# A change to a kernel

A Trainium2 kernel in raw Bass. Each change is traced through the code before it is run; then its result is given, and at the end why.

## The inputs

From the reference program:

~~~python
D_MODEL = 1024
BATCH = 1
SEQ = 512
DEPTH = 1
MIX_WIDTH = D_MODEL
HEAD_DIM = 64
N_HEADS = (MIX_WIDTH // 2) // HEAD_DIM
N_KV_HEADS = 2
ATTN_WIDTH = N_HEADS * HEAD_DIM
KV_WIDTH = N_KV_HEADS * HEAD_DIM
CONV_CH = MIX_WIDTH - ATTN_WIDTH
CONV_GROUPS = CONV_CH // HEAD_DIM
CONV_W = 31
IN_WIDTH = ATTN_WIDTH + 2 * KV_WIDTH + 2 * CONV_CH
Q_BLOCK = 128
GRID_W = 64
ROPE_THETA = 10000.0
ROPE_AXIS_DIM = HEAD_DIM // 2
N_KEYS = 128
N_EXPERTS = N_KEYS * N_KEYS
PEER_HEADS = 8
PEER_DQ = 256
PEER_TOPK = 16
TOKEN_CHUNK = 128
EPS = 1e-6
NORM_EPS = 1e-6
RWKV_HEAD = 64
RWKV_HEADS = D_MODEL // RWKV_HEAD
RWKV_DIM = RWKV_HEADS * RWKV_HEAD
DECAY_LORA = 64
ICLR_LORA = 64
GATE_LORA = 160
GN_EPS = 64e-5
RWKV_SPLIT = (RWKV_DIM, RWKV_DIM, RWKV_DIM, DECAY_LORA, ICLR_LORA, GATE_LORA)
RWKV_COLS = sum(RWKV_SPLIT)
NSA_HEAD = 64
NSA_HEADS = D_MODEL // NSA_HEAD
NSA_GROUPS = 4
NSA_HPG = NSA_HEADS // NSA_GROUPS
NSA_KV = NSA_GROUPS * NSA_HEAD
CMP_BLOCK = 32
SLC_BLOCK = 64
def setup_inputs(seed=0):
    out = dict(first_inputs(seed))
    for name, value in second_inputs(seed + 1).items():
        if name != "x":
            out[name + "_2"] = value
    return out
def setup_inputs(seed=0):
    import zlib
    import numpy as np
    out = dict(_drawn_inputs(seed))
    spreads = {}
    factors = {'q_norm_g': 7.224,
     'k_norm_g': 7.859,
     'conv_ln_b': 3.293,
     'rwkv_ln_b_2': 3.805,
     'cmp_pos_k_2': 8.0,
     'ffn_conv_b_2': 3.555}
    for name, (base, spread) in spreads.items():
        noise = np.random.default_rng([zlib.crc32(name.encode()), seed]).standard_normal(out[name].shape)
        drawn = base * np.exp(spread * noise) if base else spread * noise
        out[name] = __import__('jax').numpy.asarray(drawn.astype(out[name].dtype))
    for name, factor in factors.items():
        out[name] = (out[name] * factor).astype(out[name].dtype)
    return out
~~~

## The kernel

This version passes the check below. Parts that the changes do not touch are left out, as marked.

~~~python
import math
from contextlib import ExitStack
import numpy as np
import concourse.bass as bass
from concourse import mybir
F32 = mybir.dt.float32
BF16 = mybir.dt.bfloat16
U32 = mybir.dt.uint32
ALU = mybir.AluOpType
ACT = mybir.ActivationFunctionType
AX = mybir.AxisListType.X
P = 128
D = 1024
S = 512
NT = S // P
KD = D // P
# ... lines 17 to 27 left out
PH, TOPK, NKEYS = 8, 16, 128
# ... lines 29 to 68 left out
class Core:
    def __init__(self, nc, dram, ctx):
        self.nc, self.dram, self.ctx = nc, dram, ctx
        self.ps = ctx.enter_context(nc.psum_tensor("banks", [P, 8, 512], F32))
        self.sems = []
        self.kept_sems = []
    def sb(self, name, shape, dt=F32):
        return self.ctx.enter_context(self.nc.sbuf_tensor(name, shape, dt))
    def sem(self, name):
        self.sems.append(self.nc.alloc_semaphore(name))
        return self.sems[-1]
# ... lines 80 to 89 left out
def load_constants(k):
# ... lines 91 to 94 left out
    k.xl = k.sb("act_lo", [P, KD, S], BF16)
    k.room = k.sb("shared_room", [P, KD, S])
# ... lines 97 to 102 stand in the diff
        self.raw, self.hi, self.lo = raw, hi, lo
def new_slot(k, ctx, name):
# ... lines 105 to 107 left out
class First:
    def __init__(self, k, name, run, slot, sem=None):
        sem = sem or k.sem
        self.run, self.slot = run, slot
# ... lines 112 to 116 left out
        self.low_done = sem(f"{name}_first_lo_done")
    def load_quarter(self, sp, q):
        rows = self.quarters[q]
        for a, src in self.run.source(0):
            sp.dma_start(self.slot.raw[:, rows, a:a + src.shape[-1]], src[:, rows]).then_inc(self.landed[q], 16)
    def load(self, sp):
        for q in range(QS):
            self.load_quarter(sp, q)
    def high(self, act, q):
        rows, cols = self.quarters[q], slice(0, self.run.width)
        act.wait_ge(self.landed[q], 16 * len(self.run.source(0)))
        act.copy(self.slot.hi[:, rows, cols], self.slot.raw[:, rows, cols]).then_inc(self.high_done, 1)
# ... lines 129 to 133 left out
class TileNorm:
    def __init__(self, k, ctx, name, gain, banks, xn, first=None):
        def sb(part, shape):
            return ctx.enter_context(k.nc.sbuf_tensor(f"{name}_{part}", shape, F32))
        self.k, self.gain, self.banks, self.xn = k, gain, banks, xn
        self.first = first
        self.row = sb("gain_row", [P, D])
        self.st = sb("stats", [P, 4, NT])
        self.row_landed, self.squares, self.means, self.roots, self.inverted, self.scaled, self.turned, self.high_done, \
            self.low_done = [k.sem(f"{name}_{s}") for s in ("row_landed", "squares", "means", "roots", "inverted", "scaled",
                                                            "turned", "high_done", "low_done")]
    def tile(self, t):
# ... lines 146 to 151 stand in the diff
    def mean(self, dve, t):
        dve.wait_ge(self.squares, t + 1)
        dve.tensor_scalar(self.st[:, 1, t:t + 1], self.st[:, 0, t:t + 1], 1.0 / D, EPS, ALU.mult, ALU.add).then_inc(self.means, 1)
    def root(self, act, t):
        act.wait_ge(self.means, t + 1)
        act.activation(self.st[:, 2, t:t + 1], self.st[:, 1, t:t + 1], ACT.Sqrt).then_inc(self.roots, 1)
    def scale(self, dve, t):
# ... lines 159 to 163 left out
        for h in range(2):
            half = slice(h * 512, (h + 1) * 512)
# ... lines 166 to 177 left out
        bank = self.k.ps[:, self.banks(t, h), :].rearrange("p (c t) -> p c t", t=P)
        return self.k.xh[:, 4 * h:4 * h + 4, toks], self.k.xl[:, 4 * h:4 * h + 4, toks], bank
    def high(self, act, t):
        for h in range(2):
            hi, lo, bank = self.columns(t, h)
            act.wait_ge(self.turned, 2 * t + h + 1)
            act.copy(hi, bank).then_inc(self.high_done, 1)
# ... lines 185 to 189 left out
    def columns_ready(self, pe, d):
        pe.wait_ge(self.low_done, 2 * NT - 1 if d < 4 else 2 * NT)
class BankNorm:
    def __init__(self, k, ctx, name, gain, bank, tmp, junk):
        def sb(part, shape):
            return ctx.enter_context(k.nc.sbuf_tensor(f"{name}_{part}", shape, F32))
        self.k, self.gain, self.bank, self.tmp, self.junk = k, gain, bank, tmp, junk
        self.row = sb("gain_row", [P, D])
        self.st = sb("stats", [P, 6, NT])
        self.row_landed, self.squares, self.summed, self.means, self.roots, self.inverted, self.scaled, self.added = [
# ... lines 200 to 205 stand in the diff
    def mean(self, dve, t):
        st = self.st
# ... lines 208 to 211 left out
    def root(self, act, t):
        act.wait_ge(self.means, t + 1)
        act.activation(self.st[:, 4, t:t + 1], self.st[:, 3, t:t + 1], ACT.Sqrt).then_inc(self.roots, 1)
    def scale_and_add(self, dve, t):
# ... lines 216 to 220 left out
        halves = [slice(h * 512, (h + 1) * 512) for h in range(2)]
        for h, half in enumerate(halves):
# ... lines 223 to 226 left out
        for h, half in enumerate(halves):
            dve.wait_ge(self.scaled, 2 * t + h + 1)
            dve.tensor_tensor(self.k.x[:, t, half], self.tmp[:, t % 2, half], self.k.x[:, t, half], ALU.add
                              ).then_inc(self.added, 1)
class Chunks:
    def __init__(self, count, width, weights_stationary, source, take=None, acts=None, helper=None, helper_waits=None,
                 helper_frees=False, before=None, enter=None, rows=None, sums=None):
        self.count, self.width, self.stationary = count, width, weights_stationary
        self.source, self.take, self.acts = source, take, acts
        self.helper, self.helper_waits, self.helper_frees = helper, helper_waits, helper_frees
        self.before, self.enter = before, enter
# ... lines 238 to 244 stand in the diff
        first = First(k, name, runs[0], slots[0])
    plan = [(r, local) for r in runs for local in range(r.count)]
    total = len(plan)
    taken_by, helped_by = [0], [0]
    for r, _ in plan:
        taken_by.append(taken_by[-1] + (4 if r.take else 0))
        helped_by.append(helped_by[-1] + (4 if r.helper else 0))
    landed = [k.sem(f"{name}_landed{s}") for s in range(2)]
    hi_done, lo_done, ready, helped, taken = [k.sem(f"{name}_{s}") for s in ("hi_done", "lo_done", "bank_ready", "bank_helped",
                                                                             "bank_taken")]
    def weights(c):
        r, local = plan[c]
        slot = slots[c % 2]
        return [part[:, 0:r.rows(local), 0:r.width] for part in (slot.raw, slot.hi, slot.lo)]
    def bank(c, j):
        return ps[:, 4 * (c % 2) + j, :]
# ... lines 261 to 273 left out
    progress = Progress()
    progress.ready, progress.taken, progress.taken_by, progress.total = ready, taken, taken_by, total
    with nc.Block() as block:
# ... lines 277 to 286 left out
        def _(sp):
            def load(c):
                if c >= 2:
                    wait_low(sp, c - 2)
                raw, _, _ = weights(c)
                for a, src in plan[c][0].source(plan[c][1]):
# ... lines 293 to 295 left out
            if own:
                first.load(sp)
            if total > 1:
# ... lines 299 to 316 stand in the diff
        @block.scalar
        def _(act):
            def high(c):
                r, local = plan[c]
                raw, hi, _ = weights(c)
                pieces = len(r.source(local))
                act.wait_ge(landed[c % 2], 16 * pieces_before(c) + 16 * pieces)
# ... lines 324 to 331 stand in the diff
            def help_chunk(c):
                r, local = plan[c]
                if r.helper is None:
                    return
                for j in range(4):
                    act.wait_ge(ready, 4 * c + (j + 1))
                    if r.helper_waits is not None:
                        r.helper_waits(act, progress, c, local, j)
# ... lines 340 to 355 left out
            def low(c):
                raw, hi, lo = weights(c)
                dve.wait_ge(hi_done, c)
                dve.tensor_tensor(lo, raw, hi, ALU.subtract).then_inc(lo_done, 1)
# ... lines 360 to 386 left out
        def _(pe):
# ... lines 388 to 416 left out
            elif own:
                for q, rows in enumerate(first.quarters):
                    pe.wait_ge(first.low_done, q + 1)
                    for j in range(4):
                        m = rows_of_bank(0, j, rows)
                        if q == QS - 1:
                            m.then_inc(ready, 1)
            for c in range(1 if lead is not None or own else 0, total):
# ... lines 425 to 429 left out
class NormBetween:
    def __init__(self, norm):
# ... lines 432 to 437 stand in the diff
            norm.root(act, t)
            norm.high(act, t)
    def vector(self, dve, progress, take):
        norm = self.norm
        for t in range(NT):
            take(t)
# ... lines 444 to 454 left out
class PostBetween:
    def __init__(self, post, norm):
# ... lines 457 to 462 stand in the diff
        for t in range(NT):
# ... lines 464 to 497 stand in the diff
            sp.dma_start(self.k.dram["out"][t * P:(t + 1) * P, :], self.k.x[:, t, :]).then_inc(self.stored, 16)
        sp.wait_ge(self.stored, 16 * NT)
class FirstNorm:
    def __init__(self, k, norm, first):
        self.k, self.norm, self.first = k, norm, first
# ... lines 503 to 508 stand in the diff
            sp.dma_start(k.x[:, t, :], k.dram["x"][t * P:(t + 1) * P, :]).then_inc(self.x_landed[t], 16)
# ... lines 510 to 566 stand in the diff
    def source(local):
        return [(0, view[:, :, bass.ds(local * width + first, width)])]
    return source
NQK = NH + NKV
class MixIn:
    def __init__(self, k, ctx, qkv, ag):
        def sb(name, shape):
            return ctx.enter_context(k.nc.sbuf_tensor(name, shape, F32))
# ... lines 575 to 578 left out
        self.st = sb("qk_stats", [P, 4, NT, NQK])
# ... lines 580 to 587 left out
        self.count = 0
    def load(self, sp):
        sp.dma_start(self.rope[:], self.k.dram["rope"].rearrange("(t p) c -> p t c", p=P)).then_inc(self.loaded, 16)
        sp.dma_start(self.gains[:], self.k.dram["qk_gains"]).then_inc(self.loaded, 16)
    def link(self, dve, ins):
        self.count += 1
        ins.then_inc(self.steps, 1)
        dve.wait_ge(self.steps, self.count)
# ... lines 596 to 607 left out
        qk, st = self.qkv[:, :, 0:NQK * HD], self.st
# ... lines 609 to 616 left out
        t, qkv, st, sq, rope, rot = j, self.qkv, self.st, self.sq, self.rope, self.rot
# ... lines 618 to 625 left out
        for half in range(2):
# ... lines 627 to 642 left out
        def sb(name, shape, dt=F32):
            return stage.enter_context(nc.sbuf_tensor(name, shape, dt))
# ... lines 645 to 710 left out
                def link(ins):
                    mix.link(dve, ins)
# ... lines 713 to 867 left out
class EarlyColumns:
    def __init__(self, k, ctx, rows):
        def sb(name, shape, dt=F32):
            return ctx.enter_context(k.nc.sbuf_tensor(name, shape, dt))
        self.k = k
        self.keys = sb("keys", [P, 2, NKEYS])
        self.iota16 = sb("iota16", [P, TOPK])
# ... lines 875 to 894 left out
    def store(self, sp, i):
        sp.wait_ge(self.ge_done, i + 1)
        sp.dma_start(self.k.dram["early_gelu"][:, i, :], self.ge[:, i % 4, :]).then_inc(self.ge_stored[i % 4], 16)
# ... lines 898 to 903 left out
    def bank(self, i):
        return 4 + i % 4 if i < EARLY_PICKING else 6 + i % 2
# ... lines 906 to 928 left out
    def gelu(self, act, i):
        act.wait_ge(self.h_ready, i + 1)
# ... lines 931 to 936 stand in the diff
    with ExitStack() as stage:
        def sb(name, shape, dt=F32):
            return stage.enter_context(nc.sbuf_tensor(name, shape, dt))
        keys, iota16 = early.keys, early.iota16
        sc = sb("key_scores", [P, 2, NHH, NKEYS])
# ... lines 942 to 954 stand in the diff
        out = sb("picked", [P, 2, 3, PH * TOPK])
        flatf = sb("picked_rows_f", [P, 2, PH * TOPK])
# ... lines 957 to 959 left out
        sc_read = k.sem("keys_read")
# ... lines 961 to 966 left out
        with nc.Block() as block:
# ... lines 968 to 1031 left out
            def _(dve):
# ... lines 1033 to 1043 left out
                count = [0]
                def link(ins):
                    count[0] += 1
                    ins.then_inc(steps, 1)
                    dve.wait_ge(steps, count[0])
# ... lines 1049 to 1079 stand in the diff
                    gate = rows.gates[:] if t == 0 else out[:, slot, 2, :]
                    ins = dve.tensor_tensor(gate.rearrange("p (h k) -> p h k", k=TOPK), ex[:, slot],
                                            tot[:, 1, :].unsqueeze(2).to_broadcast([P, PH, TOPK]), ALU.mult)
                    if t == 0:
                        link(ins)
                        for f in range(2):
                            link(dve.scalar_tensor_tensor(flatf[:, f, :], out[:, slot, f, :], float(NKEYS), out[:, slot, 1 - f, :],
# ... lines 1087 to 1092 stand in the diff
    def __init__(self, k, ctx):
        def sb(name, shape, dt=F32):
            return ctx.enter_context(k.nc.sbuf_tensor(name, shape, dt))
# ... lines 1096 to 1100 left out
        self.first = sb("first_tile_normed", [P, D])
# ... lines 1102 to 1131 left out
        first = stage.enter_context(nc.sbuf_tensor("one_hot_first", [P, 2, NB // TI, NKEYS, TI], BF16))
# ... lines 1133 to 1137 left out
        halves = k.sem("picked_as_16")
# ... lines 1139 to 1145 left out
        stored = [k.sem(f"piece_stored{s}") for s in range(2)]
# ... lines 1147 to 1153 left out
                def store(c):
                    sp.wait_ge(kept, QUADS * c + QUADS)
                    sp.dma_start(k.dram["gates"][c], tab[:, c % 2]).then_inc(stored[c % 2], 16)
# ... lines 1157 to 1232 left out
    at0, end, out = d * DT, (d + 1) * DT, []
# ... lines 1234 to 1236 left out
        at0 = stop
# ... lines 1238 to 1243 left out
        def sb(name, shape, dt=F32):
            return stage.enter_context(nc.sbuf_tensor(name, shape, dt))
# ... lines 1246 to 1278 left out
        added = k.sem("gathered_row_added")
# ... lines 1280 to 1452 left out
class AfterExperts:
    def __init__(self, k, ctx, norm, first, xn):
        def sb(name, shape):
            return ctx.enter_context(k.nc.sbuf_tensor(name, shape, F32))
        self.k, self.norm, self.first, self.junk = k, norm, first, xn
        self.acc = sb("expert_sums", [P, KD, DT])
        self.row = sb("final_gain_row", [P, D])
        self.st = sb("final_stats", [P, 4, NT])
        self.row_landed, self.by_act, self.by_dve, self.turned, self.added, self.squares, self.means, self.roots, \
            self.inverted, self.scaled = [k.sem(f"final_{s}") for s in (
# ... lines 1463 to 1476 stand in the diff
            half = slice(h * 512, (h + 1) * 512)
            dve.wait_ge(self.turned, n + 1)
            dve.tensor_tensor(self.k.x[:, t, half], self.k.ps[:, SUM_BANKS[n], :], self.k.x[:, t, half], ALU.add
                              ).then_inc(self.added, 1)
    def square(self, act, t):
        if t >= 1:
            act.wait_ge(self.added, 2 * t)
        act.activation(self.junk[:, t, :], self.k.x[:, t, :], ACT.Square, accum_out=self.st[:, 0, t:t + 1]
                       ).then_inc(self.squares, 1)
    def mean(self, dve, t):
        dve.wait_ge(self.squares, t + 1)
        dve.tensor_scalar(self.st[:, 1, t:t + 1], self.st[:, 0, t:t + 1], 1.0 / D, EPS, ALU.mult, ALU.add).then_inc(self.means, 1)
    def root(self, act, t):
        act.wait_ge(self.means, t + 1)
        act.activation(self.st[:, 2, t:t + 1], self.st[:, 1, t:t + 1], ACT.Sqrt).then_inc(self.roots, 1)
    def scale(self, dve, t):
# ... lines 1493 to 1498 left out
    def square_scaled(self, act, t):
        act.wait_ge(self.scaled, t + 1)
# ... lines 1501 to 1506 stand in the diff
        self.root(act, 0)
# ... lines 1508 to 1557 stand in the diff
        norm = self.norm
        for n in range(2 * (NT - 1)):
# ... lines 1560 to 1562 left out
            for c in range(4):
                last = pe.transpose(self.k.ps[:, SUM_BANKS[n], c * P:(c + 1) * P],
# ... lines 1565 to 1576 stand in the diff
    return 4 + 2 * (t % 2) + h
def tail_banks(t, h):
    return 2 * t + h
class GateParts:
    RAW = 3
    def __init__(self, k, ctx, count):
        def sb(name, shape, dt=F32):
            return ctx.enter_context(k.nc.sbuf_tensor(name, shape, dt))
        self.k, self.count = k, count
        self.raw = sb("gate_parts_raw", [P, self.RAW, KD, P])
        self.parts = sb("gate_parts", [P, 2, 2, KD, P], BF16)
        self.landed = [k.sem(f"gate_parts_landed{n}") for n in range(self.RAW)]
        self.stored = [k.sem(f"gate_parts_stored{n}") for n in range(2)]
# ... lines 1590 to 1596 stand in the diff
        c, half = divmod(p, 2)
        first = RW_COLS + NSA_COLS + half * D + c * P
        sp.dma_start(self.raw[:, p % self.RAW], self.w_in[:, :, first:first + P]).then_inc(self.landed[p % self.RAW], 16)
    def high(self, act, p):
        act.wait_ge(self.landed[p % self.RAW], 16 * (p // self.RAW + 1))
        if p >= 2:
            act.wait_ge(self.stored[p % 2], 16 * (p // 2))
        act.copy(self.parts[:, p % 2, 0], self.raw[:, p % self.RAW]).then_inc(self.w_high, 1)
    def low(self, pool, p):
        pool.wait_ge(self.w_high, p + 1)
        pool.tensor_tensor(self.parts[:, p % 2, 1], self.raw[:, p % self.RAW], self.parts[:, p % 2, 0],
                           ALU.subtract).then_inc(self.w_low, 1)
# ... lines 1609 to 1614 stand in the diff
def block_one(k):
    nc = k.nc
    with ExitStack() as stage:
        qkv = stage.enter_context(nc.sbuf_tensor("qkv_tokens", [P, NT, QKV], F32))
        ag = stage.enter_context(nc.sbuf_tensor("glu_columns", [P, 2 * KC, S], F32))
        w = k.dram["w_in"]
        mix = MixIn(k, stage, qkv, ag)
        runs = [Chunks(2, QKV // 2, False, weight_columns(w, 0, QKV // 2), mix.squares, helper=mix.keep_qkv, helper_frees=True),
# ... lines 1623 to 1627 left out
        with ExitStack() as inner:
            xn = inner.enter_context(nc.sbuf_tensor("norm1_scaled", [P, NT, D], F32))
# ... lines 1630 to 1632 left out
            stream_product(k, "w_in", runs, [k.slot0, new_slot(k, inner, "w_in")], first=first, lead=lead, beside=mix.load,
                           along=lead.cols_in, zeroed=pads)
# ... lines 1635 to 1643 left out
    with ExitStack() as stage:
        sel = stage.enter_context(nc.sbuf_tensor("picked_columns", [P, 3, DT], F32))
        early = EarlyColumns(k, stage, rows)
        def along(sp, progress, lo_done):
# ... lines 1648 to 1651 left out
        with ExitStack() as inner:
            pq = inner.enter_context(nc.sbuf_tensor("peer_queries", [P, 2 * PH, S], F32))
            with ExitStack() as weights:
                xn = pq[:, 0:2 * NT, :].rearrange("p (t h) s -> p t (h s)", h=2)
                norm = TileNorm(k, weights, "norm2", "norm2_g", tail_banks, xn, first=rows.first[:])
                def columns_ready(pe, progress, local, j, d):
                    if local == 0 and j == 0 and d in (0, 4):
                        norm.columns_ready(pe, d)
                query_run = Chunks(4, 512, True, weight_columns(k.dram["peer_wq"], 0, 512),
# ... lines 1661 to 1667 stand in the diff
        run_experts(k, rows)
# ... lines 1669 to 1723 left out
    def __init__(self, eng, engine, sems):
        self.eng, self.engine, self.sems = eng, engine, sems
        self.tile, self.n = {}, {}
    def begin(self, part, j):
        self.tile[part], self.n[part] = j, 0
    def done(self, part, ins, name="-", hold=False):
# ... lines 1730 to 1735 left out
    def wait(self, part, engine, j, name, before=0):
# ... lines 1737 to 1740 left out
    turn(0, 0, invert=True, chained=False, prepare=True)
# ... lines 1742 to 1747 left out
        def sb(name, shape, dt=F32):
            return ctx.enter_context(k.nc.sbuf_tensor(name, shape, dt))
# ... lines 1750 to 1764 left out
        def sb(name, shape, dt=F32):
            return stage.enter_context(nc.sbuf_tensor(name, shape, dt))
# ... lines 1767 to 1783 left out
        L = sb("low", [P, 2, 2, NCH, P], BF16)
# ... lines 1785 to 1787 left out
        added = sb("added", [P, 2, 2, 2, NCH * HALF], BF16)
# ... lines 1789 to 1791 left out
        st = sb("state", [P, 2, P])
# ... lines 1793 to 1815 left out
        stored = [k.sem(f"rw_gates_stored{n}") for n in range(2)]
# ... lines 1817 to 2143 left out
                def root(j):
                    steps.wait("prepare", "tensor", j, "norm")
                    done(act.activation(nrm[:], ps[:, 0, :], ACT.Sqrt), "root")
# ... lines 2147 to 2473 left out
        self.stored = [k.sem(f"z_stored{n}") for n in range(3)]
# ... lines 2475 to 2479 left out
        def sb(name, shape):
            return ctx.enter_context(self.k.nc.sbuf_tensor(name, shape, F32))
# ... lines 2482 to 2486 left out
    def bank(self, p):
        return (2 if p < CAUSAL_FIRST else 6) + p % 2
# ... lines 2489 to 2493 left out
    def store(self, sp, p):
        sp.wait_ge(self.mixed, p + 1)
        rows = slice(0, self.width(p))
        sp.dma_start(self.k.dram["z"][p, rows], self.zout[rows, p % 3, :]).then_inc(self.stored[p % 3], 16)
# ... lines 2498 to 2554 left out
def nsa_projection(k, ctx, q, ckv, ks, kw, v, gl, cw, ri, ob):
    split = k.sem("nsa_in_split")
# ... lines 2557 to 2561 left out
    KC0, KS0, VS0, KW0, VW0, GL0 = (base + n for n in (1024, 1536, 1792, 2048, 2304, 2560))
    def halves(first, second, width):
        return lambda local: [(0, w[:, :, bass.ds(first(local), width)]), (width, w[:, :, bass.ds(second(local), width)])]
# ... lines 2565 to 2569 left out
    def take_compressed(dve, c, j, bank):
# ... lines 2571 to 2575 left out
    def take_keys(dve, c, j, bank):
# ... lines 2577 to 2585 left out
        for g in range(2):
            own = slice(g * HD, (g + 1) * HD)
# ... lines 2588 to 2591 left out
    def take_values(dve, c, j, bank):
        splits[0] += 1
        dve.tensor_copy(v[0][:, j, :], bank).then_inc(split, 1)
        dve.wait_ge(split, splits[0])
        return dve.tensor_tensor(v[1][:, j, :], bank, v[0][:, j, :], ALU.subtract)
    runs = [
# ... lines 2598 to 2606 stand in the diff
    lead = AfterExperts(k, ctx, norm, first, ob)
    def along(sp, progress, lo_done):
        sp.wait_ge(norm.turned, 2 * NT)
        cw.load(k, sp)
        sp.wait_ge(progress.ready, 4 * 5)
        for p in range(2):
            ri.load(sp, p)
# ... lines 2614 to 2619 left out
class CompressedTables:
    def __init__(self, k, ctx):
        self.tabs = ctx.enter_context(k.nc.sbuf_tensor("cmp_tables", [P, NT, 2, S], F32))
        self.landed = k.sem("cmp_tables_landed")
class Alibi:
    def __init__(self, k, ctx):
# ... lines 2626 to 2639 left out
        def sb(name, shape):
            return stage.enter_context(nc.sbuf_tensor(name, shape, F32))
# ... lines 2642 to 2743 left out
        def sb(name, shape):
            return stage.enter_context(nc.sbuf_tensor(name, shape, F32))
# ... lines 2746 to 2748 left out
        st = sb("cmp_stats", [P, 4, H])
# ... lines 2750 to 2802 left out
                def link(ins):
                    count[0] += 1
                    ins.then_inc(steps, 1)
                    dve.wait_ge(steps, count[0])
# ... lines 2807 to 2860 left out
        def sb(name, shape, dt=F32):
            return stage.enter_context(nc.sbuf_tensor(name, shape, dt))
# ... lines 2863 to 2871 left out
        both = sb("nsa_both", [P, NT, HD])
# ... lines 2873 to 2973 left out
                def link(ins):
                    count[0] += 1
                    ins.then_inc(steps, 1)
                    dve.wait_ge(steps, count[0])
# ... lines 2978 to 3024 left out
    turned, high, low, stored = [k.sem(f"nsa_out_{s}") for s in ("turned", "high", "low", "stored")]
# ... lines 3026 to 3053 left out
        self.count = 0
# ... lines 3055 to 3067 left out
        def link(ins):
            self.count += 1
            ins.then_inc(self.steps, 1)
            dve.wait_ge(self.steps, self.count)
        n = 4 * local + j
        own, theirs = self.sig[:, n, 0, :], self.other[:, n, :]
# ... lines 3074 to 3100 left out
        def link(ins):
            n[0] += 1
            ins.then_inc(self.steps, 1)
            dve.wait_ge(self.steps, self.NSTEP * c + n[0])
# ... lines 3105 to 3112 left out
        ins = dve.scalar_tensor_tensor(acc[:, j, :], zin[:, j, 0:S], vec(FCONV_AT, 3), acc[:, j, :], ALU.mult, ALU.add)
# ... lines 3114 to 3123 left out
        def sb(name, shape, dt=F32):
            return stage.enter_context(k.nc.sbuf_tensor(name, shape, dt))
# ... lines 3126 to 3139 left out
        post = BankNorm(k, stage, "mix_post", "norm_mix_post_2", lambda t, h: 4 * h + t, tmp, xn)
        norm = TileNorm(k, stage, "ffn_pre", "norm_ffn_pre_2", lambda t, h: 4 * h + t, xn)
# ... lines 3142 to 3176 left out
        def sb(name, shape, dt=F32, stage=mixing):
            return stage.enter_context(k.nc.sbuf_tensor(name, shape, dt))
# ... lines 3179 to 3314 left out
~~~

## The check

Each version is built for the chip and then run in the instruction-level simulator with its race detector on. The run must end, and the outputs must be finite and agree with the reference within bounds. A version can fail by a data race, a semaphore race, a deadlock, NaN or inf, wrong values, a read of memory that it has not written, or a refusal by the build. The simulator fills memory that was never written with NaN and refuses most reads of bytes that still belong to an earlier tile.

## Change 1, to the kernel above

~~~diff
--- before.py
+++ after.py
@@ -97,6 +97,7 @@
     k.oah = k.sb("shared_hi", [P, KD, S], BF16)
     k.oal = k.sb("shared_lo", [P, KD, S], BF16)
     k.slot0 = Slot(k.room[:], k.oah[:], k.oal[:])
+    k.ones1 = k.sb("one_a_row", [P, 1])
 QS = 4
 class Slot:
     def __init__(self, raw, hi, lo):
@@ -146,6 +147,8 @@
         return self.first if t == 0 and self.first is not None else self.xn[:, t, :]
     def load(self, sp):
         sp.dma_start(self.row[:], self.k.dram[self.gain].unsqueeze(0).to_broadcast([P, D])).then_inc(self.row_landed, 16)
+    def table(self, act):
+        act.activation(self.st[:, 2, 0:1], self.k.ones1[:], ACT.Sqrt)
     def square(self, act, t):
         act.activation(self.xn[:, t, :], self.k.x[:, t, :], ACT.Square,
                        accum_out=self.st[:, 0, t:t + 1]).then_inc(self.squares, 1)
@@ -200,6 +203,8 @@
             k.sem(f"{name}_{s}") for s in ("row_landed", "squares", "summed", "means", "roots", "inverted", "scaled", "added")]
     def load(self, sp):
         sp.dma_start(self.row[:], self.k.dram[self.gain].unsqueeze(0).to_broadcast([P, D])).then_inc(self.row_landed, 16)
+    def table(self, act):
+        act.activation(self.st[:, 4, 0:1], self.k.ones1[:], ACT.Sqrt)
     def square(self, act, t, h):
         act.activation(self.junk[:, t, h * 512:(h + 1) * 512], self.k.ps[:, self.bank(t, h), :], ACT.Square,
                        accum_out=self.st[:, h, t:t + 1]).then_inc(self.squares, 1)
@@ -238,7 +243,7 @@
         self.rows = rows or (lambda local: KD)
         self.sums = sums or (lambda local: (0, True, True))
 def stream_product(k, name, runs, slots, first=None, lead=None, tail=None, along=None, beside=None, zeroed=None,
-                   split=None, split_run=None):
+                   split=None):
     nc, ps = k.nc, k.ps
     own = first is None
     if own:
@@ -299,18 +304,20 @@
                 load(1)
             if beside is not None:
                 beside(sp)
+            if split is not None:
+                for p in range(split.RAW):
+                    split.load(sp, p)
             for c in range(2, total):
                 load(c)
-                if split is not None and plan[c] == (split_run, 1):
-                    for p in range(split.RAW):
-                        split.load(sp, p)
+                if split is not None:
+                    for p in split.beside_chunk(c - 2):
+                        split.pass_on(sp, p)
             if along is not None:
                 along(sp, progress, lo_done)
             if split is not None:
-                for p in range(split.count):
-                    split.store(sp, p)
-                    if p + split.RAW < split.count:
-                        split.load(sp, p + split.RAW)
+                for c in (total - 2, total - 1):
+                    for p in split.beside_chunk(c):
+                        split.pass_on(sp, p)
                 split.finish(sp)
             if tail is not None:
                 tail.sync(sp)
@@ -324,8 +331,8 @@
                 if c >= 2:
                     act.wait_ge(ready, 4 * (c - 1))
                 act.copy(hi, raw).then_inc(hi_done, 1)
-                if split is not None and r is split_run:
-                    for p in split.beside_chunk(local):
+                if split is not None:
+                    for p in split.beside_chunk(c):
                         split.high(act, p)
             def pieces_before(c):
                 return sum(len(plan[n][0].source(plan[n][1])) for n in range(1, c) if n % 2 == c % 2)
@@ -432,6 +439,7 @@
         self.norm = norm
     def scalar(self, act, progress, c):
         norm = self.norm
+        norm.table(act)
         for t in range(NT):
             act.wait_ge(progress.taken, progress.taken_by[c] + t + 1)
             norm.square(act, t)
@@ -457,6 +465,66 @@
         self.post, self.norm = post, norm
     def scalar(self, act, progress, c):
         post, norm = self.post, self.norm
+        def second_half(t):
+            act.wait_ge(progress.ready, 4 * c + t + 1)
+            post.square(act, t, 1)
+            post.root(act, t)
+        def again(t):
+            act.wait_ge(post.added, 2 * t + 2)
+            norm.square(act, t)
+            norm.root(act, t)
+        post.table(act)
+        for t in range(NT):
+            act.wait_ge(progress.ready, 4 * (c - 1) + t + 1)
+            post.square(act, t, 0)
+        second_half(0)
+        second_half(1)
+        again(0)
+        second_half(2)
+        again(1)
+        norm.high(act, 0)
+        second_half(3)
+        again(2)
+        norm.high(act, 1)
+        again(3)
+        norm.high(act, 2)
+        norm.high(act, 3)
+    def vector(self, dve, progress, take):
+        post, norm = self.post, self.norm
+        def own(t):
+            post.mean(dve, t)
+            post.scale_and_add(dve, t)
+        def again(t):
+            norm.mean(dve, t)
+            norm.scale(dve, t)
+        own(0)
+        own(1)
+        again(0)
+        own(2)
+        again(1)
+        norm.low(dve, 0)
+        own(3)
+        again(2)
+        norm.low(dve, 1)
+        again(3)
+        norm.low(dve, 2)
+        norm.low(dve, 3)
+    def tensor(self, pe, bank):
+        norm = self.norm
+        bank(0)
+        bank(1)
+        bank(2)
+        norm.turn(pe, 0)
+        bank(3)
+        for t in range(1, NT):
+            norm.turn(pe, t)
+class StoreTail:
+    def __init__(self, k, post):
+        self.k, self.post = k, post
+        self.stored = k.sem("result_stored")
+    def scalar(self, act, progress, c):
+        post = self.post
+        post.table(act)
         for t in range(NT):
             act.wait_ge(progress.ready, 4 * (c - 1) + t + 1)
             post.square(act, t, 0)
@@ -464,34 +532,13 @@
             act.wait_ge(progress.ready, 4 * c + t + 1)
             post.square(act, t, 1)
             post.root(act, t)
-            if norm is not None:
-                act.wait_ge(post.added, 2 * t + 2)
-                norm.square(act, t)
-                norm.root(act, t)
-                norm.high(act, t)
     def vector(self, dve, progress, take):
-        post, norm = self.post, self.norm
         for t in range(NT):
-            post.mean(dve, t)
-            if norm is not None and t >= 1:
-                norm.low(dve, t - 1)
-            post.scale_and_add(dve, t)
-            if norm is not None:
-                norm.mean(dve, t)
-                norm.scale(dve, t)
-        if norm is not None:
-            norm.low(dve, NT - 1)
+            self.post.mean(dve, t)
+            self.post.scale_and_add(dve, t)
     def tensor(self, pe, bank):
         for t in range(NT):
             bank(t)
-        if self.norm is not None:
-            for t in range(NT):
-                self.norm.turn(pe, t)
-class StoreTail(PostBetween):
-    def __init__(self, k, post):
-        super().__init__(post, None)
-        self.k = k
-        self.stored = k.sem("result_stored")
     def sync(self, sp):
         for t in range(NT):
             sp.wait_ge(self.post.added, 2 * t + 2)
@@ -503,6 +550,7 @@
         self.x_landed = [k.sem(f"x_landed{t}") for t in range(NT)]
         self.ident_landed = k.sem("ident_landed")
         self.cols_landed = k.sem("cols_landed")
+        self.one_set = k.sem("one_set")
     def sync(self, sp):
         k = self.k
         def tile(t):
@@ -510,57 +558,66 @@
         tile(0)
         self.norm.load(sp)
         sp.dma_start(k.ident[:], k.dram["ident"]).then_inc(self.ident_landed, 16)
-        tile(1)
         self.first.load_quarter(sp, 0)
         self.first.load_quarter(sp, 1)
-        tile(2)
+        tile(1)
         self.first.load_quarter(sp, 2)
         self.first.load_quarter(sp, 3)
+        tile(2)
         tile(3)
         sp.dma_start(k.cols[:], k.dram["cols"]).then_inc(self.cols_landed, 16)
     def cols_in(self, sp, progress, lo_done):
         sp.wait_ge(self.cols_landed, 16)
     def pool(self, pool):
-        for q in range(QS):
-            self.first.low(pool, q)
+        pool.memset(self.k.ones1[:], 1.0).then_inc(self.one_set, 1)
     def scalar(self, act, first):
         norm = self.norm
         def square(t):
             act.wait_ge(self.x_landed[t], 16)
             norm.square(act, t)
             norm.root(act, t)
+        act.wait_ge(self.one_set, 1)
+        norm.table(act)
         square(0)
-        square(1)
-        norm.high(act, 0)
         first.high(act, 0)
         first.high(act, 1)
-        square(2)
-        norm.high(act, 1)
+        norm.high(act, 0)
+        square(1)
         first.high(act, 2)
         first.high(act, 3)
+        norm.high(act, 1)
+        square(2)
+        norm.high(act, 2)
         square(3)
-        norm.high(act, 2)
         norm.high(act, 3)
     def vector(self, dve):
-        norm = self.norm
-        for t in range(NT):
+        norm, first = self.norm, self.first
+        norm.mean(dve, 0)
+        norm.scale(dve, 0)
+        first.low(dve, 0)
+        first.low(dve, 1)
+        norm.low(dve, 0)
+        norm.mean(dve, 1)
+        norm.scale(dve, 1)
+        first.low(dve, 2)
+        first.low(dve, 3)
+        norm.low(dve, 1)
+        for t in (2, 3):
             norm.mean(dve, t)
-            if t >= 2:
-                norm.low(dve, t - 2)
             norm.scale(dve, t)
-        norm.low(dve, NT - 2)
-        norm.low(dve, NT - 1)
+            norm.low(dve, t)
     def tensor(self, pe, weights_split, bank, ready):
         norm = self.norm
         pe.wait_ge(self.ident_landed, 16)
         norm.turn(pe, 0)
-        norm.turn(pe, 1)
-        weights_split()
+        pe.wait_ge(self.first.low_done, QS // 2)
         for t in range(NT):
             pe.wait_ge(norm.low_done, 2 * t + 2)
             bank(t, slice(0, KD // 2))
-            if t + 2 < NT:
-                norm.turn(pe, t + 2)
+            if t + 1 < NT:
+                norm.turn(pe, t + 1)
+            if t == 0:
+                weights_split()
             bank(t, slice(KD // 2, KD)).then_inc(ready, 1)
 def weight_columns(w, first, width):
     view = w.rearrange("(k p) n -> p k n", p=P)
@@ -931,6 +988,8 @@
         if i >= 4:
             act.wait_ge(self.ge_stored[i % 4], 16 * (i // 4))
         act.activation(self.ge[:, i % 4, :], self.k.ps[:, self.bank(i), 0:DT], ACT.Gelu_apprx_tanh).then_inc(self.ge_done, 1)
+PIECES = ((0, 0, 1, 16), (16, 1, 3, 8), (32, 3, 8, 4), (52, 8, 16, 1))
+CANDIDATES = 60
 def pick_experts(k, pq, sel, rows, early):
     nc, ps = k.nc, k.ps
     NHH = 2 * PH
@@ -942,13 +1001,18 @@
         sc2 = sb("key_scores_rest", [P, NHH, NKEYS])
         val = sb("key_best", [P, NHH, TOPK])
         idx = sb("key_best_at", [P, NHH, TOPK], U32)
-        idxf = sb("key_best_at_f", [P, NHH, TOPK])
-        cand = sb("pair_scores", [P, PH, TOPK * TOPK])
-        cand2 = sb("pair_scores_rest", [P, PH, TOPK * TOPK])
+        idx16 = sb("key_best_at_16", [P, 2, PH * TOPK, 2], BF16)
+        cand = sb("pair_scores", [P, PH, CANDIDATES])
+        cand2 = sb("pair_scores_rest", [P, PH, CANDIDATES])
         best = sb("pair_best", [P, PH, TOPK])
         pos = sb("pair_best_at", [P, PH, TOPK], U32)
-        half = sb("pair_halves", [P, 2, PH * TOPK], U32)
-        halff = sb("pair_halves_f", [P, 2, PH * TOPK])
+        posf = sb("pair_best_at_f", [P, PH * TOPK])
+        past = sb("pair_pieces_past", [P, 5, PH * TOPK])
+        shift = sb("pair_shifts", [P, 4, PH * TOPK], U32)
+        line = sb("pair_lines", [P, PH * TOPK])
+        half16 = sb("pair_halves_16", [P, 2, PH * TOPK], BF16)
+        iota256 = sb("iota_16_by_16", [P, TOPK, TOPK], BF16)
+        hits = sb("pair_hits", [P, 2, PH, TOPK, TOPK], BF16)
         top = sb("pair_shifted", [P, PH, TOPK])
         ex = sb("pair_exp", [P, 2, PH, TOPK])
         tot = sb("pair_sum", [P, 2, PH])
@@ -1049,31 +1113,62 @@
                 def tile(t, slot):
                     dve.wait_ge(kept, t + 1)
                     best_of(NHH, lambda m: sc[:, slot, m, :], sc2, val, idx, link)
-                    dve.tensor_copy(idxf[:], idx[:]).then_inc(sc_read, 1)
+                    at4 = idx[:].rearrange("p (h f) j -> p h f j", f=2)
+                    for f in range(2):
+                        ins = dve.tensor_copy(idx16[:, f].rearrange("p (h j) two -> p h j two", j=TOPK),
+                                              at4[:, :, f, :].unsqueeze(3).to_broadcast([P, PH, TOPK, 2]))
+                    ins.then_inc(sc_read, 1)
                     v4 = val[:].rearrange("p (h f) j -> p h f j", f=2)
-                    link(dve.tensor_tensor(cand[:].rearrange("p h (a b) -> p h a b", b=TOPK),
-                                           v4[:, :, 0, :].unsqueeze(3).to_broadcast([P, PH, TOPK, TOPK]),
-                                           v4[:, :, 1, :].unsqueeze(2).to_broadcast([P, PH, TOPK, TOPK]), ALU.add))
+                    for at0, a0, a1, width in PIECES:
+                        n = a1 - a0
+                        ins = dve.tensor_tensor(cand[:, :, at0:at0 + n * width].rearrange("p h (a b) -> p h a b", b=width),
+                                                v4[:, :, 0, a0:a1].unsqueeze(3).to_broadcast([P, PH, n, width]),
+                                                v4[:, :, 1, 0:width].unsqueeze(2).to_broadcast([P, PH, n, width]), ALU.add)
+                    link(ins)
                     best_of(PH, lambda m: cand[:, m, :], cand2, best, pos, link)
                     if t >= 1:
                         dve.wait_ge(expd, t)
                     dve.tensor_tensor(top[:], best[:], best[:, :, 0:1].to_broadcast([P, PH, TOPK]),
                                       ALU.subtract).then_inc(shifted, 1)
                     flat = pos[:].rearrange("p h k -> p (h k)")
-                    dve.tensor_scalar(half[:, 0, :], flat, 4, None, ALU.logical_shift_right)
-                    link(dve.tensor_scalar(half[:, 1, :], flat, 15, None, ALU.bitwise_and))
-                    link(dve.tensor_copy(halff[:], half[:]))
+                    link(dve.tensor_copy(posf[:], flat))
+                    dve.tensor_scalar(past[:, 0, :], posf[:], float(PIECES[1][0]), None, ALU.is_ge)
+                    dve.tensor_scalar(past[:, 1, :], posf[:], float(PIECES[2][0]), None, ALU.is_ge)
+                    link(dve.tensor_scalar(past[:, 2, :], posf[:], float(PIECES[3][0]), 2.0, ALU.is_ge, ALU.mult))
+                    dve.tensor_tensor(past[:, 3, :], past[:, 0, :], past[:, 1, :], ALU.add)
+                    link(dve.scalar_tensor_tensor(past[:, 4, :], past[:, 1, :], 4.0, past[:, 0, :], ALU.mult, ALU.add))
+                    link(dve.tensor_tensor(past[:, 3, :], past[:, 3, :], past[:, 2, :], ALU.add))
+                    dve.scalar_tensor_tensor(past[:, 4, :], past[:, 2, :], 19.5, past[:, 4, :], ALU.mult, ALU.add)
+                    link(dve.tensor_scalar(shift[:, 0, :], past[:, 3, :], -1.0, 4.0, ALU.mult, ALU.add))
+                    link(dve.tensor_tensor(shift[:, 1, :], flat, shift[:, 0, :], ALU.logical_shift_right))
+                    dve.tensor_copy(line[:], shift[:, 1, :])
+                    link(dve.tensor_tensor(shift[:, 2, :], shift[:, 1, :], shift[:, 0, :], ALU.logical_shift_left))
+                    dve.tensor_tensor(half16[:, 0, :], line[:], past[:, 4, :], ALU.subtract)
+                    link(dve.tensor_tensor(shift[:, 3, :], flat, shift[:, 2, :], ALU.bitwise_xor))
+                    link(dve.tensor_copy(half16[:, 1, :], shift[:, 3, :]))
                     if t >= 3:
                         dve.wait_ge(taken, t - 2)
-                    i4 = idxf[:].rearrange("p (h f) j -> p h f j", f=2)
-                    for f, buf in ((0, cand), (1, cand2)):
-                        hit = buf[:].rearrange("p h (a b) -> p (h a) b", b=TOPK)
-                        link(dve.tensor_tensor(hit, halff[:, f, :].unsqueeze(2).to_broadcast([P, PH * TOPK, TOPK]),
-                                               iota16[:].unsqueeze(1).to_broadcast([P, PH * TOPK, TOPK]), ALU.is_equal))
-                        hit4 = buf[:].rearrange("p h (a b) -> p h a b", b=TOPK)
-                        link(dve.tensor_tensor(hit4, hit4, i4[:, :, f, :].unsqueeze(2).to_broadcast([P, PH, TOPK, TOPK]),
-                                               ALU.mult))
-                        link(dve.tensor_reduce(out[:, slot, f, :], hit, AX, ALU.add))
+                    for f in range(2):
+                        ins = dve.tensor_tensor(hits[:, f],
+                                                half16[:, f, :].rearrange("p (h k) -> p h k", k=TOPK).unsqueeze(2).to_broadcast(
+                                                    [P, PH, TOPK, TOPK]),
+                                                iota256[:].unsqueeze(1).to_broadcast([P, PH, TOPK, TOPK]), ALU.is_equal)
+                    link(ins)
+                    for f in range(2):
+                        hit = hits[:, f].rearrange("p h j (k two) -> p (h j) k two", two=2)
+                        ins = dve.tensor_tensor(hit, hit, idx16[:, f].unsqueeze(2).to_broadcast([P, PH * TOPK, TOPK // 2, 2]),
+                                                ALU.mult)
+                    link(ins)
+                    n = TOPK // 2
+                    while n > 1:
+                        for f in range(2):
+                            ins = dve.tensor_tensor(hits[:, f, :, 0:n, :], hits[:, f, :, 0:n, :], hits[:, f, :, n:2 * n, :], ALU.add)
+                        link(ins)
+                        n //= 2
+                    for f in range(2):
+                        ins = dve.tensor_tensor(out[:, slot, f, :].rearrange("p (h k) -> p h k", k=TOPK),
+                                                hits[:, f, :, 0, :], hits[:, f, :, 1, :], ALU.add)
+                    link(ins)
                     dve.wait_ge(expd, t + 1)
                     link(dve.tensor_reduce(tot[:, 0, :], ex[:, slot], AX, ALU.add))
                     link(dve.reciprocal(tot[:, 1, :], tot[:, 0, :]))
@@ -1087,6 +1182,7 @@
                                                           ALU.mult, ALU.add))
                         ins = dve.tensor_copy(rows.index[:], flatf[:])
                     ins.then_inc(picked, 1)
+                link(dve.tensor_copy(iota256[:], iota16[:].unsqueeze(2).to_broadcast([P, TOPK, TOPK])))
                 for t in range(NT):
                     tile(t, t % 2)
 class ExpertRows:
@@ -1463,14 +1559,11 @@
                 "row_landed", "kept_even", "kept_odd", "turned", "added", "squares", "means", "roots", "inverted", "scaled")]
         self.flat = self.acc[:].rearrange("p d t -> p (d t)")
     def sync(self, sp):
-        self.first.load_quarter(sp, 0)
         sp.dma_start(self.row[:], self.k.dram["final_g"].unsqueeze(0).to_broadcast([P, D])).then_inc(self.row_landed, 16)
         self.norm.load(sp)
-        for q in range(1, QS):
-            self.first.load_quarter(sp, q)
+        self.first.load(sp)
     def pool(self, pool):
-        for q in range(QS):
-            self.first.low(pool, q)
+        pass
     def add(self, dve, t):
         for h in range(2):
             n = 2 * (t - 1) + h
@@ -1501,6 +1594,7 @@
         self.norm.square(act, t)
     def scalar(self, act, first):
         norm = self.norm
+        norm.table(act)
         self.square(act, 0)
         for b in (0, 2, 4):
             act.copy(self.flat[:, b * 512:(b + 1) * 512], self.k.ps[:, b, :]).then_inc(self.by_act, 1)
@@ -1508,50 +1602,54 @@
         self.square(act, 1)
         self.root(act, 1)
         self.square_scaled(act, 0)
+        norm.root(act, 0)
         first.high(act, 0)
-        norm.root(act, 0)
         first.high(act, 1)
+        norm.high(act, 0)
+        self.square_scaled(act, 1)
         self.square(act, 2)
+        first.high(act, 2)
         self.root(act, 2)
-        self.square_scaled(act, 1)
-        norm.high(act, 0)
-        first.high(act, 2)
         norm.root(act, 1)
         first.high(act, 3)
+        norm.high(act, 1)
+        self.square_scaled(act, 2)
         self.square(act, 3)
         self.root(act, 3)
-        self.square_scaled(act, 2)
-        norm.high(act, 1)
         norm.root(act, 2)
+        norm.high(act, 2)
         self.square_scaled(act, 3)
-        norm.high(act, 2)
         norm.root(act, 3)
         norm.high(act, 3)
     def vector(self, dve):
-        norm = self.norm
+        norm, first = self.norm, self.first
         for b in (1, 3, 5):
             dve.tensor_copy(self.flat[:, b * 512:(b + 1) * 512], self.k.ps[:, b, :]).then_inc(self.by_dve, 1)
         self.mean(dve, 0)
         self.add(dve, 1)
         self.scale(dve, 0)
         self.mean(dve, 1)
+        norm.mean(dve, 0)
+        norm.scale(dve, 0)
+        self.scale(dve, 1)
+        first.low(dve, 0)
+        first.low(dve, 1)
+        norm.low(dve, 0)
         self.add(dve, 2)
-        norm.mean(dve, 0)
-        self.scale(dve, 1)
-        norm.scale(dve, 0)
+        first.low(dve, 2)
         self.mean(dve, 2)
+        norm.mean(dve, 1)
+        norm.scale(dve, 1)
+        first.low(dve, 3)
         self.add(dve, 3)
-        norm.mean(dve, 1)
+        norm.low(dve, 1)
         self.scale(dve, 2)
-        norm.low(dve, 0)
-        norm.scale(dve, 1)
         self.mean(dve, 3)
         norm.mean(dve, 2)
+        norm.scale(dve, 2)
         self.scale(dve, 3)
-        norm.low(dve, 1)
-        norm.scale(dve, 2)
+        norm.low(dve, 2)
         norm.mean(dve, 3)
-        norm.low(dve, 2)
         norm.scale(dve, 3)
         norm.low(dve, 3)
     def tensor(self, pe, weights_split, bank, ready):
@@ -1565,12 +1663,14 @@
                                     self.acc[:, 4 * h + c, t * P:(t + 1) * P], self.k.ident[:])
             last.then_inc(self.turned, 1)
         norm.turn(pe, 0)
-        weights_split()
+        pe.wait_ge(self.first.low_done, QS // 2)
         for t in range(NT):
             pe.wait_ge(norm.low_done, 2 * t + 2)
             bank(t, slice(0, KD // 2))
             if t + 1 < NT:
                 norm.turn(pe, t + 1)
+            if t == 0:
+                weights_split()
             bank(t, slice(KD // 2, KD)).then_inc(ready, 1)
 SUM_BANKS = [0, 1, 2, 3, 6, 7]
 def lead_banks(t, h):
@@ -1590,7 +1690,7 @@
         self.w_high, self.w_low = [k.sem(f"gate_parts_{s}") for s in ("high", "low")]
         self.w_in = k.dram["w_in_2"].rearrange("(k p) n -> p k n", p=P)
     def beside_chunk(self, c):
-        return {1: range(0, 2), 2: range(2, 8), 3: range(8, self.count)}.get(c, ())
+        return {1: range(0, 6), 3: range(6, 8), 4: range(8, 12), 5: range(12, self.count)}.get(c, ())
     def load(self, sp, p):
         if p >= self.RAW:
             sp.wait_ge(self.w_low, p - self.RAW + 1)
@@ -1609,6 +1709,10 @@
     def store(self, sp, p):
         sp.wait_ge(self.w_low, p + 1)
         sp.dma_start(self.k.dram["gate_parts"][p], self.parts[:, p % 2]).then_inc(self.stored[p % 2], 16)
+    def pass_on(self, sp, p):
+        self.store(sp, p)
+        if p + self.RAW < self.count:
+            self.load(sp, p + self.RAW)
     def finish(self, sp):
         for n in range(2):
             sp.wait_ge(self.stored[n], 16 * (self.count // 2))
@@ -1661,7 +1765,7 @@
                                    lambda eng, c, j, bank: eng.tensor_copy(pq[:, 4 * c + j, :], bank),
                                    before=columns_ready, enter=NormBetween(norm))
                 stream_product(k, "w_out", [out_run, query_run], [k.slot0, new_slot(k, weights, "w_out")], first=ahead,
-                               beside=norm.load, along=along, split=GateParts(k, weights, 2 * KD), split_run=query_run)
+                               beside=norm.load, along=along, split=GateParts(k, weights, 2 * KD))
             pick_experts(k, pq, sel, rows, early)
         spread_gates(k, sel, rows, early)
     with experts:
@@ -2598,9 +2702,9 @@
         Chunks(1, 512, False, halves(lambda c: VS0, lambda c: VW0, 256), take_values),
         Chunks(2, 512, True, halves(lambda c: base + 512 * c, lambda c: base + 256 + 512 * c, 256), take_q),
         Chunks(1, 512, True, halves(lambda c: KS0, lambda c: KW0, 256), take_keys),
+        Chunks(1, 512, True, halves(lambda c: KC0, lambda c: KC0 + 256, 256), take_compressed),
         Chunks(1, 48, False, halves(lambda c: GL0, lambda c: GL0 + 24, 24),
                lambda dve, c, j, bank: dve.tensor_copy(gl[:, j, :], bank[:, 0:48])),
-        Chunks(1, 512, True, halves(lambda c: KC0, lambda c: KC0 + 256, 256), take_compressed),
     ]
     norm = TileNorm(k, ctx, "mix_pre", "norm_mix_pre_2", lead_banks, ob)
     first = First(k, "nsa_in", runs[0], k.slot0)
~~~

### Trace

1. Hunks, in diff order:
- Core gains `ones1` [P,1]. `TileNorm.table` writes `st[:,2,0:1]` and `BankNorm.table` writes `st[:,4,0:1]`.
- `stream_product` drops `split_run`. SP interleaves `pass_on` with the chunk loads, and ACT's `split.high` is indexed by the global c.
- `NormBetween` calls `table`. `PostBetween` gets a new skew, and `StoreTail` becomes its own class.
- `FirstNorm`: new DMA order, pool memset with `one_set`, `first.low` on DVE, PE waits for half of the weights.
- `pick_experts`: 60 candidates, a piecewise decode, bf16 `hits`.
- `AfterExperts`: reordered ACT and DVE streams, `first.low` on DVE, `weights_split` later.
- `GateParts` gets a new `beside_chunk` and `pass_on`. In the NSA runs the compressed run moves ahead of the gate run.

2. `ones1`: who writes it before the first read? Pool does `memset(...).then_inc(self.one_set, 1)`, and ACT does `act.wait_ge(self.one_set, 1)` before `norm.table(act)`. Later `table` calls sit on the same ACT queue. The cell `st[:,2,0:1]` is written again by `root(0)`, which waits for `means`; that follows the square issued after `table`, and ScalarE is strict FIFO. Ordered.

3. GateParts, count 16, RAW 3. The new keys 1, 3, 4, 5 and the old local keys 1 to 3 of a four-chunk query run both fit total = 6.
- SP: raw loads 0,1,2; load(2); load(3); pass_on 0..5; load(4); load(5); pass_on 6,7; `along`; pass_on 8..15.
- ACT chunk 1, high(2): needs `stored[0]>=16`, from store(0) after load(3), which waits for low(1). Its `hi_done` comes before the split work in `high(1)`.
- ACT chunk 3, high(7): `stored[1]>=48` from stores 1,3,5, and load 7 is issued by pass_on(4).
- ACT chunk 4, high(10): `stored[0]>=80` needs store(8), issued after `along`. The old code also stalled in chunk 4 after its copy, at high(2), on a store issued after `along`, so `along` sees the same ACT progress.
- Last: high(15) needs `stored[1]>=112`, stores 1..13. No cycle in the printed lines; the DVE loop is left out.

4. FirstNorm. PE waits `first.low_done>=2`, rows 0..3, before `bank(0, 0:4)`; `weights_split()` comes before rows 4..7.
- DVE first.low(0),(1) need first.high(0),(1), which ACT issues before norm.high(0).
- ACT root(1) needs mean(1), after norm.low(0), after norm.high(0), after turn(0). This advances.
- turn(2) reuses turn(0)'s banks under lead-style numbering, after `low_done>=4`.
- The tail t=3 goes mean, scale, turn, high, low. No cycle.

5. PostBetween. PE goes bank 0,1,2, turn(0), bank 3, turn 1..3. Does turn(0) overwrite banks 0 and 4 too early? It follows norm.scale(0), which comes after own(0) on DVE; own(0) consumed those banks. Does norm.high(0) overwrite `xh` under bank(3)? It writes token tile 0, while bank(3) as token tile 3 reads only tile 3. ACT second_half(2) needs bank(2), ahead of turn(0). second_half(3) needs bank(3), after turn(0), whose scale precedes own(2). It advances.

6. Candidates: starts 0, 16, 32, 52, sizes 16, 16, 20, 8, total 60. Every pair with (a+1)(b+1)<=16 is covered: a=2 needs b<=4 and has 8, a=7 needs b<=1 and has 4.
- Shifts are 4,3,2,0 (4 minus 0,1,2,4). Offsets are 0, 1, 5 and 39+5=44.
- pos 16: 16>>3=2, less 1 gives 1, rest 0. pos 51: 51>>2=12, less 5 gives 7, rest 3. pos 59: 59-44=15, rest 0. Correct.
- `hits[h,j,k]` is half[h,k]==j, multiplied by idx16[h,j] and summed over j through n=8,4,2 and the last pair. There is one nonzero term at most 127, exact in bf16.
- Each same-engine read follows a `link`. For instance `line` is copied, then shift 2 is linked, then `line` is read.
- Bytes: 19456 become 19712, growth 256. The total cannot be formed.
- iota16's landing wait is in left-out lines.

7. AfterExperts, cross-engine progress.
- ACT root(1) needs mean(1). norm.root(0) needs norm.mean(0), fed by square_scaled(0).
- DVE first.low(0),(1) meet highs 0,1. norm.low(0) needs norm.high(0), from turn(0).
- ACT square(2) needs added 4, from add(2). DVE first.low(2) meets first.high(2), issued after square(2).
- norm.root(1) needs norm.mean(1), fed by square_scaled(1). square(3) needs added 6, from add(3), after first.low(3), which meets first.high(3). No deadlock.

8. PSUM banks in the same stage. `SUM_BANKS = [0, 1, 2, 3, 6, 7]`. DVE `add(3)` has n = 2*(3-1)+h = 4, 5, so it reads `ps[:, 6]` and `ps[:, 7]`. The norm is built with `lead_banks`, 4+2*(t%2)+h: turn(0) writes banks 4,5 and turn(1) writes 6,7. What keeps turn(1) behind add(3)?
- Old DVE order: `self.add(dve, 3)`, `norm.mean(dve, 1)`, ..., `norm.scale(dve, 1)`. turn(1) transposes what scale(1) makes, so add(3) had finished.
- New DVE order: `norm.mean(dve, 1)`, `norm.scale(dve, 1)`, `first.low(dve, 3)`, `self.add(dve, 3)`. The scale now comes first.

9. Other edges into turn(1): PE has passed `first.low_done>=2` and `norm.low_done>=2`. Both are met by DVE work before add(2). `weights_split()` comes after turn(1), and even all four first.lows precede add(3). add(3) waits only for `self.turned` n+1 = 5, 6, which PE raised before turn(0). The body of `turn` is left out. Its data need is tile 1's scaling, and the previous order needed nothing on `added`.

10. Timing. After norm.scale(1), DVE must wait for first.high(3), which ACT issues after norm.root(1), and then run first.low(3). PE meanwhile can transpose into bank 6, so add(3) may take norm columns in place of expert sums for tile 3. The Trainium skill's PSUM page says a TensorE write and a VectorE access to the same bank and quadrant together is a collision. Here nothing orders them at all.

11. Remaining banks: product bank(0) writes ps 0 after norm.low(0), later than add(1). bank(2) writes ps 2 after `low_done>=6`, later than add(2). Those hold. The NSA run swap keeps a source paired with its own take. Its effect on `along` past `progress.ready` 20 lies in left-out lines.

12. Weighing: the forecast is a data race on PSUM banks 6 and 7, PE `norm.turn(1)` against DVE `add(3)`. Wrong values would be its consequence, but the race detector should report first. Left open are a wait on `added` inside the unseen `turn` and the hidden iota16 wait.

Verdict before the run: it fails with a data race (chance of passing: 7 in 100).

### Result

The version failed with a data race.

~~~text
PsumBankConflict: PSUM bank conflict (core 0): PE WRITE(banks) and the earlier DVE READ(banks) both use PSUM bank 6, partitions 0-31, and nothing orders them: the earlier instruction is DVE instruction #1947 and engine PE is only synchronized with DVE instructions through #1944.
Prior Instruction I-10861 : DVE TensorTensor wait:S[final_turned]>=5 out=[dt.float32@x_tokens_set+3072:[[4096, 128], [1, 512]]] in=[dt.float32@banks_set+3072:[[4096, 128], [1, 512]], dt.float32@x_tokens_set+3072:[[4096, 128], [1, 512]]] op=AluOpType.add  update:S[final_added]++1
Current Instruction I-11092 :  PE Matmult wait:S[mix_pre_scaled]>=3 out=[dt.float32@banks_set+3072:[[4096, 128], [1, 128]]] in=[dt.float32@ident_set:[[128, 128], [1, 128]], dt.float32@nsa_out_set+1024:[[4096, 128], [1, 128]]] start_tensor_calc=True stop_tensor_calc=True is_transpose=True tile_size=(128, 128) tile_position=(0, 0) 
~~~

## Trying a fix

Step 8 found this fault. DVE #1947 is the first half of `add(3)`, waiting for `final_turned` 5 and reading bank 6. The PE transpose of `turn(1)` waits only for `mix_pre_scaled` 3, the first half of `norm.scale(1)`, which now stands before the add.

~~~diff
--- before.py
+++ after.py
@@ -1640,7 +1640,7 @@
         self.mean(dve, 2)
         norm.mean(dve, 1)
+        self.add(dve, 3)
         norm.scale(dve, 1)
         first.low(dve, 3)
-        self.add(dve, 3)
         norm.low(dve, 1)
         self.scale(dve, 2)
~~~

With `add(3)` ahead of `norm.scale(1)`, the `mix_pre_scaled` wait of `turn(1)` covers both reads, of banks 6 and 7. The add needs only `final_turned` 5 and 6, raised before `turn(0)`, so no cycle arises and no count changes. The risk is a later fault hidden so far: the `PostBetween` order, the swapped NSA runs beside `along`, or the picked values. The printed lines show none of these. Chance of passing: 84 in 100.

The patched version passed the check.

The run confirms the moved line: the whole check passed, though on a chip the patched version was not run. The patch cures the fault, since both reads of tile 3's sums now precede the increments that release the transposes. It gives up the early `norm.scale(dve, 1)`, which again follows `add(3)`. In `AfterExperts.tensor`, `pe.wait_ge(self.added, 6)` before `norm.turn(pe, t + 1)` at t = 0 would also supply the order (not run).

## Why change 1 failed

The Trainium skill's PSUM page gives the rule: two engines that use one bank and quadrant must be ordered. Of DVE's own work, a semaphore increment on a DVE compute instruction covers only that instruction and the work ahead of it in the DVE queue. Before the change the add stood ahead of the scale, so `scaled` covered it. A chip is exposed as well: the transpose can overwrite expert sums not yet added, and an overlap raises the bank collision (not run).

The trace in hindsight. The forecast before the run was right. Steps 8 and 9 decided it, and both hold. The doubt of step 12 about a hidden wait on `added` inside `turn` is settled by the message, which finds PE synchronized with DVE only through #1944, while the add is #1947. Step 9 leaves out that `turn(1)` also follows `bank(0, ...)` in the PE queue, which adds no order against `add(3)`.

The patched version passed, which closes the doubt of step 12 about iota16 for the simulator. Steps 3 and 6 rested partly on left-out lines, and step 11 left the effect of the NSA run swap on `along` open; the pass shows no fault there, but no run tested those hunks alone.

To carry over. When the instructions of one engine are reordered, list which earlier reads each semaphore increment covered by queue order, and check that every PSUM bank or buffer reused behind that semaphore is still read before the increment, or that another wait orders the reuse after the read.
